# A change to a kernel

A Trainium2 kernel in raw Bass. Each change is traced through the code before it is run; then its result is given, and at the end why.

## The inputs

From the reference program:

~~~python
D_MODEL = 1024
BATCH = 1
SEQ = 128
DEPTH = 1
DEC_BATCH = 1
DEC_SEQ = 512
PAST_LEN = 128
GRID_W = 64
HEAD_DIM = 64
N_HEADS = D_MODEL // 128
N_KV_HEADS = N_HEADS // 4
KV_GROUP = N_HEADS // N_KV_HEADS
ATTN_CH = N_HEADS * HEAD_DIM
KV_CH = N_KV_HEADS * HEAD_DIM
CONV_CH = D_MODEL // 2
CONV_WIDTH = 31
POOL_WINDOWS = (2, 4, 8, 16)
POOL_GROUPS = 4
POOL_CH = D_MODEL // 2
POOL_GROUP_CH = POOL_CH // POOL_GROUPS
FOURIER_HEADS = 4
FOURIER_CH = D_MODEL // 2
FOURIER_HEAD_CH = FOURIER_CH // FOURIER_HEADS
MIX_WIDTH = ATTN_CH + CONV_CH + POOL_CH + FOURIER_CH
IN_COLS = ATTN_CH + 2 * KV_CH + 2 * CONV_CH + POOL_CH + FOURIER_CH
N_EXPERT_GROUPS = 4
EXPERTS_PER_GROUP = 4
N_EXPERTS = N_EXPERT_GROUPS * EXPERTS_PER_GROUP
TOP_K_IN_GROUP = 2
EXPERT_FF = D_MODEL // 4
ROPE_THETA = 10000.0
ROPE_PAIRS_PER_AXIS = HEAD_DIM // 4
Q_BLOCK = 128
EPS = 1e-6
N_MOD = 6
kernel_name = 'hybrid_flow_prefix_trunk_step'
~~~

The reference program's inputs, by name, type and shape:

~~~text
x_prompt: float32 [1, 128, 1024]
x_sample: float32 [1, 512, 1024]
cache_k: float32 [1, 1, 128, 2, 64]
cache_v: float32 [1, 1, 128, 2, 64]
c: float32 [1, 1024]
c_ctx: float32 [1024]
w_ada: float32 [1, 1024, 6144]
b_ada: float32 [1, 6144]
norm_mix: float32 [1, 1024]
norm_ffn: float32 [1, 1024]
w_in: float32 [1, 1024, 2816]
w_out: float32 [1, 2048, 1024]
q_norm: float32 [1, 64]
k_norm: float32 [1, 64]
conv_w: float32 [1, 31, 512]
conv_b: float32 [1, 512]
conv_ln_g: float32 [1, 512]
conv_ln_b: float32 [1, 512]
pool_w: float32 [1, 4, 128, 128]
pool_scale: float32 [1, 512]
router_group_w: float32 [1, 1024, 4]
router_group_b: float32 [1, 4]
router_expert_w: float32 [1, 1024, 16]
router_expert_b: float32 [1, 16]
moe_w_gate: float32 [1, 16, 1024, 256]
moe_w_up: float32 [1, 16, 1024, 256]
moe_w_down: float32 [1, 16, 256, 1024]
final_norm: float32 [1024]
~~~

## The kernel

This version passes the check below. Parts that the changes do not touch are left out, as marked.

~~~python
from contextlib import ExitStack
import numpy as np
import concourse.bass as bass
from concourse import mybir
P = 128
D = 1024
KB = D // P
N_LAT, N_CTX = 512, 128
TOK = N_LAT + N_CTX
TT = TOK // P
LT = N_LAT // P
HEADS, KV, HD = 8, 2, 64
GRP = HEADS // KV
QKV = (HEADS + 2 * KV) * HD
TAPS = 31
HALF = TAPS // 2
CU = HALF + N_LAT + HALF + N_CTX + HALF
CY = N_LAT + HALF + N_CTX
WINDOWS = (2, 4, 8, 16)
PPAD = 8
PU = PPAD + N_LAT + PPAD + N_CTX + PPAD
NE, EPG, NG, FF = 16, 4, 4, 256
CHUNK = 2048
NRAW = 4
# ... lines 25 to 31 left out
HN = N_LAT // 2 + 1
ROW_C, ROW_NMIX, ROW_NFFN, ROW_FIN, ROW_BADA, ROW_CB, ROW_LG, ROW_LB, ROW_PS = 0, 16, 24, 32, 40, 88, 92, 96, 100
N_ROWS = 104
# ... lines 35 to 40 left out
def build(nc, x_prompt, x_sample, cache_k, cache_v, c, c_ctx, w_ada, b_ada, norm_mix, norm_ffn, w_in, w_out,
# ... lines 42 to 47 left out
    MUL, ADD, SUB = ALU.mult, ALU.add, ALU.subtract
    STREAM = [("ada", n) for n in range(6)] + [("w_in", 0), ("ada", 6), ("ada", 7), ("w_in", 1)]
# ... lines 50 to 54 left out
    WO_SLOT = [raw_of % NRAW for raw_of in (STREAM.index(("w_in", N_WIN - 2)), STREAM.index(("dft", 0)), STREAM.index(("w_in", N_WIN - 1)), STREAM.index(("ada", N_ADA - 1)))]
    ATT_SLOT, CX_SLOT = WO_SLOT[2], WO_SLOT[3]
    RAW = 16512
    HL = RAW + 32768
# ... lines 59 to 61 left out
    L = R2 + 40960
# ... lines 63 to 78 left out
    hT = at("hT", [KB, 2, TOK], R1, f32r)
    xs = at("xs", [TT, D], L)
    xn = at("xn", [KB, TOK], R2)
    hf = [at(f"hf{s}", [TOK], R2 + 26912 + 2560 * s) for s in range(2)]
# ... lines 83 to 85 left out
    pool_u = at("pool_u", [4, PU], R2)
# ... lines 87 to 89 left out
    gate_s = [at("gate_s0", [TOK], R2 + 37408), at("gate_s1", [TOK], L + 37888)]
# ... lines 91 to 96 left out
    pool_wt = at("pool_wt", [4, P], HL + 12288)
    fpq = at("fpq", [4, 2, TOK], R1)
# ... lines 99 to 101 left out
    zc = [at(f"zc{b}", [TOK], L + 2560 * b) for b in range(4)]
# ... lines 103 to 106 left out
    mix1 = at("mix1", [KB, 2, TOK], R1, f32r)
    mix2 = at("mix2", [KB, 2, TOK], R2, f32r)
# ... lines 109 to 114 left out
    qc = at("qc", [HEADS, 2, HD], L + 30720, f32r)
    qT = [at(f"qT{s}", [N_LAT], o, f32r) for s, o in enumerate((L + 34816, L + 36864, L + 38912, RAW + 8192 * ATT_SLOT))]
    qT2 = [at(f"qT2{s}", [N_LAT], HL + 24576 + 2048 * s, f32r) for s in range(2)]
    pb = [at(f"pb{s}", [N_LAT], o) for s, o in enumerate([HL + 12288 + 2048 * n for n in range(3)] + [RAW + 8192 * ATT_SLOT + 2048 * n for n in (1, 2, 3)])]
    cx, dn = at("cx", [N_LAT], RAW + 8192 * CX_SLOT), at("dn", [N_LAT], RAW + 8192 * CX_SLOT + 2048)
# ... lines 120 to 129 left out
    lgT = at("lgT", [TOK], L + 5376)
    h2k = [at(f"h2k{t}", [D], o) for t, o in enumerate((HL, HL + 4096, HL + 8192, HL + 12288, HL + 16384))]
    x2T = at("x2T", [KB, TOK], RAW + 12288)
# ... lines 133 to 157 left out
    m_raw = [at(f"m_raw{n}", [CHUNK], o) for n, o in enumerate(M_SLOT)]
    gu_lo = [[at(f"gu_lo{s}{u}", [KB, FF], M_SLOT[3 * s + u], f32r) for u in range(2)] for s in range(SETS)]
    d_lo = [at(f"d_lo{s}", [2, D], M_SLOT[3 * s + 2], f32r) for s in range(SETS)]
    gu_hi = [at(f"gu_hi{q}", [KB, 2 * FF], R, f32r) for q, R in enumerate((RAW, HL))]
# ... lines 162 to 176 left out
    ident, ones = small("ident", [P]), small("ones", [P])
    vec, tapw = small("vec", [N_ROWS]), small("tapw", [TAPS * 4])
# ... lines 179 to 189 left out
    PS = ctx.enter_context(nc.psum_tensor("ps", [P, 4096], f32))
    def pair(n, w=TOK):
        return PS[:, 1024 * n:1024 * n + w]
    def halves(n):
        return PS[:, 1024 * n:1024 * n + 1024].rearrange("p (h x) -> p h x", h=2)[:, :, 0:TOK // 2]
    def bank(n, a=0, b=512):
        return PS[:, 512 * n + a:512 * n + b]
# ... lines 197 to 215 left out
    pm_ps, pm_hi, pm_lo, fm_ps, fm_hi, fm_lo = sems("pm_ps pm_hi pm_lo fm_ps fm_hi fm_lo")
    khi_made, klo_made, v1_made, kT_ps, kT_made = sems("khi_made klo_made v1_made kT_ps kT_made")
    kB_set, qs_hi, qs_lo, qb_ps, qb_made, s_ps, mx_made, tail_made, m_made, st_ps, p_made, pv_step, cx_made = sems(
        "kB_set qs_hi qs_lo qb_ps qb_made s_ps mx_made tail_made m_made st_ps p_made pv_step cx_made")
# ... lines 220 to 235 left out
    wo = w_out[0].rearrange("(k p) n -> p k n", p=P)
    w_g = moe_w_gate[0].rearrange("e (p k) n -> p e k n", p=P)
    w_u = moe_w_up[0].rearrange("e (p k) n -> p e k n", p=P)
    w_d = moe_w_down[0].rearrange("e (f p) n -> p e f n", p=P)
    y_slots = y_rows.rearrange("(p s) n -> p s n", s=NTILE)
    vector_rows = ((ROW_C, c.rearrange("a (r p) -> (a r) p", p=P)),
                   (ROW_C + 8, c_ctx.rearrange("(r p) -> r p", p=P)),
                   (ROW_NMIX, norm_mix.rearrange("a (r p) -> (a r) p", p=P)),
                   (ROW_NFFN, norm_ffn.rearrange("a (r p) -> (a r) p", p=P)),
                   (ROW_FIN, final_norm.rearrange("(r p) -> r p", p=P)),
                   (ROW_BADA, b_ada.rearrange("a (r p) -> (a r) p", p=P)),
                   (ROW_CB, conv_b.rearrange("a (r p) -> (a r) p", p=P)),
                   (ROW_LG, conv_ln_g.rearrange("a (r p) -> (a r) p", p=P)),
                   (ROW_LB, conv_ln_b.rearrange("a (r p) -> (a r) p", p=P)),
                   (ROW_PS, pool_scale.rearrange("a (r p) -> (a r) p", p=P)))
# ... lines 251 to 257 stand in the diff
        s = WO_SLOT[i % NRAW]
        return s, 16 * (len(range(s, len(STREAM), NRAW)) + i // NRAW + 1)
    def wait_raw(eng, what, i):
        s, v = raw_count(STREAM.index((what, i))) if what != "w_out" else wo_count(i)
        eng.wait_ge(raw_in[s], v)
        return raw[s]
    UNITS_OF = [0 if k0 + nk < KB else 2 if what in WIDE else TT for k0, nk, _, _, what, _ in W_IN]
    FIRST_UNIT = [sum(UNITS_OF[:j]) for j in range(N_WIN)]
    N_UNITS = sum(UNITS_OF)
    UNIT_BANK = [0, 2, 4, 0] + [2, 3, 4, 5, 0] + [1, 2, 3, 4, 5] + [0, 2, 4, 0, 2, 4, 0, 2] + [4, 5, 0, 1, 2]
    UNIT_BANKS = [{b, b + 1} if n < 4 or 14 <= n < 22 else {b} for n, b in enumerate(UNIT_BANK)]
    UNIT_WAIT = [max([v + 1 for v in range(u) if UNIT_BANKS[u] & UNIT_BANKS[v]], default=0) for u in range(N_UNITS)]
    def unit_of(what, blk):
        j = [n for n in range(N_WIN) if W_IN[n][4] == what and UNITS_OF[n] and blk - W_IN[n][5] in range(UNITS_OF[n])][0]
        return FIRST_UNIT[j] + blk - W_IN[j][5]
    def wait_lo(eng, j):
        eng.wait_ge(lo_made, j + 1)
    def mixrow(k):
        return mix1[:, k] if k < 4 else mix2[:, k] if k < 8 else mix2[:, k - 8] if k < 12 else mix1[:, k - 8]
# ... lines 277 to 284 left out
    def load_weights(eng, e, q, m):
        at_e = slice(e, e + 1) if isinstance(e, int) else bass.ds(e, 1)
        src = (w_g, w_u, w_d)[m][:, at_e, :, :].rearrange("p a k n -> p (a k) n")
        eng.dma_start(m_raw[3 * q + m][:, :].rearrange("p (k n) -> p k n", k=KB if m < 2 else 2), src).then_inc(m_in[3 * q + m], 16)
    UNITS = HEADS + KV
    def n_keys(u):
        return 5 if u < HEADS else 1
    def key_count(u, kt):
        return 5 * min(u, HEADS) + max(u - HEADS, 0) + kt
    def slot_count(u, t):
        return LT * min(u, HEADS) + max(u - HEADS, 0) + t
    QB = [("q", 0), ("q", 1), ("q", 2), ("m", 0)]
    for u in range(UNITS):
        QB += [("m", u + 1)] * (u + 1 < UNITS) + [("q", u + 3)] * (u + 3 < UNITS)
    def unit_q(u):
        if u < HEADS:
            return [qs[u % 3][:, t, :, :] for t in range(LT)]
        g = u - HEADS
        return [qc[:, GRP * g + h, :, :] for h in (0, 2, 1, 3)]
    block = ctx.enter_context(nc.Block())
    @block.sync
    def _(sp):
        def chunk(n, src, k):
            s = n % NRAW
            sp.dma_start(raw[s][:, :].rearrange("p (k n) -> p k n", k=k), src).then_inc(raw_in[s], 16)
        def slot_free(n):
            if n < NRAW:
                return
            what, i = STREAM[n - NRAW]
            if what == "ada":
                sp.wait_ge(ada_used, i + 1)
            elif what == "w_in":
# ... lines 317 to 324 left out
        for row, src in vector_rows[0:6]:
            sp.dma_start(rows1[row:row + src.shape[0], :], src).then_inc(rows_in, 16)
# ... lines 327 to 329 left out
        for n, (what, i) in enumerate(STREAM):
            slot_free(n)
            if what == "ada":
                chunk(n, wa[:, i % KB:i % KB + 1, i // KB * CHUNK:(i // KB + 1) * CHUNK], 1)
            elif what == "w_in":
# ... lines 335 to 356 left out
        sp.dma_start(pool_wt[:, :, :], pool_w[0].rearrange("g c d -> c g d")).then_inc(poolw_in, 16)
# ... lines 358 to 431 left out
    def _(pe):
# ... lines 433 to 437 left out
        def transposes():
            for k in range(KB):
# ... lines 440 to 443 left out
                for t in range(TT):
                    tr = pe.transpose(pair(k % 3)[:, t * P:(t + 1) * P], xs[:, t, k * P:(k + 1) * P], idc)
                tr.then_inc(xT_ps, 1)
# ... lines 447 to 463 left out
        for b in range(4):
            tr = pe.transpose(bank(5, b * P, (b + 1) * P), a1q[:, b * P:(b + 1) * P], idc)
        tr.then_inc(a1T_ps, 1)
# ... lines 467 to 470 left out
        for j, (k0, nk, _, cols, what, _) in enumerate(W_IN):
# ... lines 472 to 475 left out
            for v in range(2 if what in WIDE else TT):
# ... lines 477 to 479 left out
                for k in range(nk):
# ... lines 481 to 483 left out
                    if what in WIDE:
                        out = halves(UNIT_BANK[u] // 2)
                        wh, wl = hi[:, k, v * P:(v + 1) * P], lo[:, k, v * P:(v + 1) * P]
                        for c in range(2):
                            tok = slice(c * TOK // 2, (c + 1) * TOK // 2)
                            pe.matmul(out[:, c], wh, hT[:, k, 0, tok], start=first, stop=False)
                            pe.matmul(out[:, c], wh, hT[:, k, 1, tok], start=False, stop=False)
                        for c in range(2):
                            tok = slice(c * TOK // 2, (c + 1) * TOK // 2)
# ... lines 493 to 509 left out
        def keys_T(kt):
# ... lines 511 to 513 left out
            if kt >= 2:
                pe.wait_ge(kT_made, kt - 1)
            for n in range(4):
                hl, j = n // 2, n % 2
                tr = pe.transpose(bank(6 + kt % 2, n * P, (n + 1) * P), ks[kt % 2][:, hl, j, :, :].rearrange("p a d -> p (a d)").bitcast(f32), ident[:, :])
            tr.then_inc(kT_ps, 1)
        for h in range(4):
            if h == 3:
                pe.wait_ge(fpq_made, 1)
            out = pair((1 + h) % 3, D).rearrange("p (a n) -> p a n", a=2)
            for t in range(LT):
                chans = fu[:, t, h * P:(h + 1) * P]
                pe.matmul(out[:, 0, 0:HN], chans, table[:, t, 0:HN], start=(t == 0), stop=(t == LT - 1))
                pe.matmul(out[:, 1, 0:HN - 2], chans, table[:, t, HN:N_LAT], start=(t == 0), stop=(t == LT - 1))
            for part in range(2):
                mm = pe.matmul(out[:, part, HN:HN + P], fu[:, LT, h * P:(h + 1) * P], cst[:, C_DPR + part * P:C_DPR + (part + 1) * P], start=True, stop=True)
            mm.then_inc(fpq_ps, 1)
            if h == 0:
                pe.wait_ge(arow_step, 1)
                for g in range(2):
                    for b in range(4):
                        tr = pe.transpose(bank(6 + g, b * P, (b + 1) * P), arow[:, g, b * P:(b + 1) * P], ident[:, :])
                tr.then_inc(arow_step, 1)
# ... lines 537 to 542 stand in the diff
                pe.wait_ge(fm_lo, 1)
            out = pair(FM_PAIR[h])
            for a, b in ((0, N_LAT), (N_LAT, TOK)):
# ... lines 546 to 570 stand in the diff
            if n >= 2:
                pe.wait_ge(mx_made, n - 1)
            if u < HEADS:
                g, q = u // GRP, qT[u % 4][:, t * P:(t + 1) * P]
                if u and t == 0:
                    pe.wait_ge(tail_made, u)
                pe.matmul(bank(2, t * P, (t + 1) * P), q, kH[:, g, 512:640], start=True, stop=True)
                mm = pe.matmul(bank(n % 2), q, kH[:, g, 0:512], start=True, stop=True)
            else:
                g = u - HEADS
                for j in range(GRP):
                    mm = pe.matmul(bank(n % 2, j * P, (j + 1) * P), qT[u % 4][:, j * P:(j + 1) * P], kH[:, g, 640:768], start=True, stop=True)
            mm.then_inc(s_ps, 1)
        def scores_T(u, kt):
            n = key_count(u, kt)
            g, key = (u // GRP, kt * P) if u < HEADS else (u - HEADS, 5 * P)
            if kt == 0:
                pe.wait_ge(qb_made, QB.index(("m", u)) + 1)
            if n >= 2:
                pe.wait_ge(p_made, n - 1)
            pe.matmul(bank(3 + n % 2), kH[:, g, key:key + P], qT[u % 4][:, :], start=True, stop=False)
            pe.matmul(bank(3 + n % 2), kB[:, g, key:key + P], qT2[u % 2][:, :], start=False, stop=True).then_inc(st_ps, 1)
        def values(u, kt):
            n = key_count(u, kt)
            pe.wait_ge(p_made, n + 1)
            if kt == 0 and u >= 2:
                pe.wait_ge(cx_made, u - 1)
            out = bank(6 + u % 2)
            if u < HEADS:
                o = u % 2
                mm = pe.matmul(out, v1[:, kt, u // GRP, o:o + 2, :].rearrange("p a d -> p (a d)"), pb[n % 6][:, :], start=(kt == 0), stop=(kt == 4))
            else:
                for o in range(2):
# ... lines 604 to 621 stand in the diff
                if u + 2 < UNITS and kt < (LT if u + 2 < HEADS else 1):
                    scores(u + 2, kt)
                if kt + 1 < n_keys(u):
                    scores_T(u, kt + 1)
                values(u, kt)
                if kt == 3 and u + 3 < UNITS:
                    to_rows("q", u + 3)
        pe.wait_ge(ones_set, 1)
        pe.wait_ge(conv_made, 4)
        over_channels(pair(0, CY), csum).then_inc(sums_ps, 1)
        def rows_T(t):
            pe.wait_ge(x2_made, TT + t + 1)
            if t == 2 or t == 3:
                pe.wait_ge(x2T_made, t - 1)
            out = pair((2, 3, 2, 3, 0)[t], D)
            for k in range(KB):
                tr = pe.transpose(out[:, k * P:(k + 1) * P], x[:, t, k * P:(k + 1) * P], ident[:, :])
            tr.then_inc(x2T_ps, 1)
        def logits(a, b):
            pe.wait_ge(x2T_made, b)
            for h in range(2):
                for j in range(4):
                    k = 4 * h + j
                    mm = pe.matmul(pair(1)[32 * j:32 * j + 32, a * P:b * P], wrc[:, k, a // LT, :], x2T[:, k, a * P:b * P], start=(h == 0), stop=(h == 1))
# ... lines 646 to 648 left out
        for i in range(N_WO):
            n, cc = i // 4, WO_PART[i % 4]
            if i == 1:
                pe.wait_ge(csq_made, 5)
                over_channels(pair(0, CY), csq[:, 0, :]).then_inc(sums_ps, 1)
# ... lines 654 to 701 left out
        def tokens(i, q, count):
# ... lines 703 to 705 left out
            out = pair(3 if isinstance(i, int) and i == 1 else 0, D)
# ... lines 707 to 709 left out
            for k in range(KB):
                tr = pe.transpose(out[:, k * P:(k + 1) * P], rows[:, k], ident[:, :])
            tr.then_inc(xt_ps, 1)
# ... lines 713 to 723 left out
        def hidden_T(i):
# ... lines 725 to 727 left out
            for f in range(2):
                tr = pe.transpose(bank(4, f * P, (f + 1) * P), hid[:, f * P:(f + 1) * P], ident[:, :])
            tr.then_inc(ht_ps, 1)
# ... lines 731 to 761 left out
    def _(act):
        act.dma_start(cst[:, C_ID:C_ID + P], cst_d[:, C_ID:C_ID + P]).then_inc(cst_in, 16)
        for row, src in vector_rows[6:10]:
            act.dma_start(rows1[row:row + src.shape[0], :], src).then_inc(rows_in, 16)
# ... lines 766 to 768 left out
        act.activation(condT[:, :, :].rearrange("p k c -> p c k"), vec[:, ROW_C:ROW_C + 16].rearrange("p (c k) -> p c k", c=2),
                       ACT.Silu).then_inc(cond_made, 1)
        act.wait_ge(cst_in, 16)
        act.activation(ident[:, :], cst[:, C_ID:C_ID + P], ACT.Copy)
# ... lines 773 to 778 left out
        def split_hi(j):
# ... lines 780 to 784 left out
            act.activation(w_hi[j % 2][:, :], wait_raw(act, "w_in", j)[:, :], ACT.Copy).then_inc(hi_made, 1)
        split_hi(0)
        act.wait_ge(ada_used, KB)
        act.activation(a1q[:, :], bank(6), ACT.Copy).then_inc(a1_made, 1)
        for k in range(KB):
            act.wait_ge(hf_made, k + 1)
            act.activation(hT[:, k, 0, :], hf[k % 2][:, :], ACT.Copy).then_inc(hhi_made, 1)
# ... lines 792 to 794 left out
        for h in range(HEADS + KV):
            src = q_norm if h < HEADS else k_norm
            act.dma_start(qk_gain[:, h * HD:(h + 1) * HD], src[0].partition_broadcast(P)).then_inc(tabs_in, 16)
        act.wait_ge(cleared, 2)
        for j, (k0, nk, col, cols, what, blk0) in enumerate(W_IN):
            if what == "pool" and blk0 == 0:
                act.wait_ge(zlist_in, 32)
            if what == "fu" and UNITS_OF[j]:
                act.wait_ge(qk_made, TT)
            for v in range(UNITS_OF[j]):
                u = FIRST_UNIT[j] + v
                act.wait_ge(unit_ps, u + 1)
                out = halves(UNIT_BANK[u] // 2) if what in WIDE else bank(UNIT_BANK[u], 0, cols)
                blk = blk0 + v
                if what in ("u", "pool"):
                    dst, edge = (cu[:, blk, :], HALF) if what == "u" else (pool_u[:, blk, :], PPAD)
                    act.activation(dst[:, edge:edge + TOK // 2], out[:, 0], ACT.Copy)
                    act.activation(dst[:, edge + TOK // 2:edge + N_LAT], out[:, 1, 0:N_LAT - TOK // 2], ACT.Copy)
                    act.activation(dst[:, 2 * edge + N_LAT:2 * edge + TOK], out[:, 1, N_LAT - TOK // 2:TOK // 2], ACT.Copy).then_inc(unit_out, 1)
                elif what == "gate":
# ... lines 815 to 817 left out
                elif what == "fu":
                    act.activation(fu[:, v, :], out, ACT.Copy).then_inc(unit_out, 1)
                else:
                    act.activation(qkv[:, v, col:col + cols], out, ACT.Copy).then_inc(unit_out, 1)
                if what == "kv":
# ... lines 823 to 826 left out
            if what == "u" and blk0 == 2:
                act.wait_ge(qk_var, 1)
                act.activation(rs_qk[:, :], ss_qk[:, :], ACT.Sqrt).then_inc(qk_rsraw, 1)
        def keys_out(kt):
            act.wait_ge(kT_ps, kt + 1)
            act.activation(kH[:, :, kt * P:(kt + 1) * P], bank(6 + kt % 2, 0, 256).rearrange("p (j s) -> p j s", j=KV), ACT.Copy)
            act.activation(kB[0:HD, :, kt * P:(kt + 1) * P], bank(6 + kt % 2, 256, 512)[0:HD, :].rearrange("p (j s) -> p j s", j=KV), ACT.Copy).then_inc(kT_made, 1)
# ... lines 834 to 836 left out
        def key_high(kt):
# ... lines 838 to 840 left out
            act.activation(ks[kt % 2][:, 0, :, :, :], ksrc.rearrange("p (j d) -> p j d", j=KV).unsqueeze(2).broadcast_to([P, KV, 2, HD]),
                           ACT.Copy).then_inc(khi_made, 1)
        def spectrum(h):
            act.wait_ge(fpq_ps, h + 1)
            got = pair((1 + h) % 3, D).rearrange("p (a n) -> p a n", a=2)
            act.activation(fpq[:, h, 0, 0:HN], got[:, 0, 0:HN], ACT.Copy)
            act.activation(fpq[:, h, 1, 1:HN - 1], got[:, 1, 0:HN - 2], ACT.Copy)
            act.activation(fpq[:, h, 0, HN:N_LAT], got[:, 0, HN - 2:0:-1], ACT.Copy)
            act.activation(fpq[:, h, :, N_LAT:TOK], got[:, :, HN:HN + P], ACT.Copy)
            act.activation(fpq[:, h, 1, HN:N_LAT], got[:, 1, HN - 3::-1], ACT.Copy, scale=-1.0).then_inc(fpq_made, 1)
# ... lines 851 to 854 left out
            spectrum(h)
            if h < 3:
                key_high(2 * h)
                key_high(2 * h + 1)
            if h < 3:
                keys_out(2 * h - 2)
                keys_out(2 * h - 1)
        keys_out(4)
        keys_out(5)
        for kt in range(6):
            vsrc = cv[:, :] if kt == 0 else qkv[:, kt - 1, 640:768]
            act.activation(v1[:, kt, :, 0:3:2, :], vsrc.rearrange("p (j d) -> p j d", j=KV).unsqueeze(2).broadcast_to([P, KV, 2, HD]),
                           ACT.Copy).then_inc(v1_made, 1)
        def queries_hi(u):
            if u >= 3:
                act.wait_ge(qb_ps, QB.index(("m", u - 3)) + 1)
# ... lines 871 to 877 stand in the diff
            if n >= 6:
                act.wait_ge(pv_step, n - 5)
            act.activation(pb[n % 6][:, :], bank(3 + n % 2), ACT.Exp, scale=HD ** -0.5).then_inc(p_made, 1)
        def take_out(u):
            act.wait_ge(pv_step, key_count(u, n_keys(u)))
            if u < HEADS:
                if u % 2 == 0 and u:
                    act.wait_ge(am_lo, u // 2)
                a, b = 64 * (u % 2), 64 * (1 - u % 2)
                act.activation(cx[a:a + 64, :], bank(6 + u % 2)[a:a + 64, :], ACT.Copy)
                act.activation(dn[a:a + 64, :], bank(6 + u % 2)[b:b + 64, :], ACT.Copy).then_inc(cx_made, 1)
            else:
                g = u - HEADS
                for o in range(2):
                    a, b, half = 64 * o, 64 * (1 - o), slice(256 * o, 256 * o + 256)
                    act.activation(cxp[g][a:a + 64, :], bank(6 + u % 2)[a:a + 64, half], ACT.Copy)
                    ins = act.activation(dnp[g][a:a + 64, :], bank(6 + u % 2)[b:b + 64, half], ACT.Copy)
                ins.then_inc(cx_made, 1)
        def attn_hi(e):
            act.wait_ge(cn_made, e + 1)
            if e < 4:
                act.activation(mix1[:, e, 0, 0:N_LAT], cx[:, :], ACT.Copy).then_inc(am_hi, 1)
            else:
                g = e - 4
                act.activation(mix1[:, 2 * g:2 * g + 2, 0, N_LAT:TOK], cxp[g][:, :].rearrange("p (b q) -> p b q", b=2), ACT.Copy).then_inc(am_hi, 1)
        for h in range(4):
            act.wait_ge(fm_ps, h + 1)
# ... lines 905 to 920 stand in the diff
            if u + 3 < HEADS:
                queries_hi(u + 3)
            if u + 1 < UNITS:
                rows_out("m", u + 1)
            if n_keys(u) > 1:
                probs(u, 1)
            if 0 < u < UNITS - 1:
                take_out(u - 1)
            for kt in range(2, n_keys(u)):
                probs(u, kt)
            if u + 3 < UNITS:
                rows_out("q", u + 3)
            if u >= 2 and u % 2 == 0 and u < HEADS:
                attn_hi(u // 2 - 1)
        def wo_split(i):
# ... lines 936 to 946 left out
            act.activation(w_hi[i % 2][:, :], raw[WO_SLOT[i % 4]][:, :], ACT.Copy).then_inc(wo_hi, 1)
# ... lines 948 to 962 left out
        act.activation(ln_r[:, :], ln_r[:, :], ACT.Exp, scale=-0.5).then_inc(ln_raw, 1)
        def silu(blk):
            act.wait_ge(ln_app, blk + 1)
            for a, b, o in ((0, N_LAT, 0), (N_LAT, TOK, HALF)):
                act.activation(zc[blk][:, a:b], cy[:, blk, a + o:b + o], ACT.Silu, bias=vec[:, ROW_LB + blk:ROW_LB + blk + 1],
                               scale=vec[:, ROW_LG + blk:ROW_LG + blk + 1]).then_inc(silu_z, 1)
# ... lines 969 to 971 left out
        for blk in range(4):
            act.activation(mix2[:, 4 + blk, 0, :], zc[blk][:, :], ACT.Copy).then_inc(cmix_hi, 1)
# ... lines 974 to 981 left out
        def rows_out_T(t):
            act.wait_ge(x2T_ps, t + 1)
            act.activation(x2T[:, :, t * P:(t + 1) * P], pair((2, 3, 2, 3, 0)[t], D).rearrange("p (k n) -> p k n", k=KB), ACT.Copy).then_inc(x2T_made, 1)
        def logits_out(n, a, b):
            act.wait_ge(lg_ps, n)
            act.activation(lgT[:, a * P:b * P], pair(1)[:, a * P:b * P], ACT.Copy).then_inc(x2T_made, 1)
# ... lines 988 to 1006 left out
        def gate_up_hi(i, u):
            q, s = hi_set(i), raw_set(i)
            act.wait_ge(m_in[3 * s + u], 16 * set_count(i))
            act.activation(gu_hi[q][:, :, u * FF:(u + 1) * FF], m_raw[3 * s + u][:, :].rearrange("p (k n) -> p k n", k=KB),
                           ACT.Copy).then_inc((g_hi, u_hi)[u], 1)
        def down_hi(i):
            q, s = hi_set(i), raw_set(i)
            act.wait_ge(m_in[3 * s + 2], 16 * set_count(i))
            act.activation(d_hi[q][:, :, :].rearrange("p f n -> p (f n)"), m_raw[3 * s + 2][:, :], ACT.Copy).then_inc(dh_made, 1)
# ... lines 1016 to 1028 left out
        def tokens_hi(i):
            act.wait_ge(xt_ps, i + 1)
            act.activation(xt_h[xt_set(i)][:, :, :].rearrange("p k n -> p (k n)"), pair(3 if isinstance(i, int) and i == 1 else 0, D), ACT.Copy).then_inc(xt_hi, 1)
# ... lines 1032 to 1034 left out
        def hidden_hi(i):
            act.wait_ge(ht_ps, i + 1)
            act.activation(ht_h[hi_set(i)][:, :, :].rearrange("p f n -> p (f n)"), bank(4, 0, FF), ACT.Copy).then_inc(ht_hi, 1)
        def out_rows(i):
# ... lines 1039 to 1042 left out
            elif i >= 2:
                act.wait_ge(y_sent[q], 16 * (i // 2))
            act.activation(ys[q][:, :], pair(3, D), ACT.Copy).then_inc(ys_made, 1)
# ... lines 1046 to 1074 left out
        def scale_first(t):
            act.wait_ge(ya_in[t], 32)
            act.activation(ya[t][:, :], ya[t][:, :], ACT.Copy, scale=gates[:, 0, t:t + 1]).then_inc(ya_scaled, 1)
# ... lines 1078 to 1093 left out
    def _(pool):
        def link(ins, n=[0]):
            ins.then_inc(pool_chain, 1)
# ... lines 1097 to 1102 left out
        pool.memset(pool_u[:, :, :], 0.0).then_inc(cleared, 1)
        pool.wait_ge(hi_made, 6)
        pool.wait_ge(cleared, 2)
        zeros = pool_u[:, :, :].rearrange("p g n -> p (g n)")[:, 0:D]
        pool.dma_start(h2_rows[TOK:TOK + P, :], zeros).then_inc(zlist_in, 16)
        pool.dma_start(y_slots[:, NE:NTILE, :], zeros.unsqueeze(1).broadcast_to([P, N_OV, D])).then_inc(zlist_in, 16)
        pool.wait_ge(tabs_in, 16 * 12)
        for g, w in enumerate(WINDOWS):
            pool.wait_ge(unit_out, unit_of("pool", g) + 1)
            src, have, a, b, s = pool_u[:, g, :], 1, 0, PU, 0
            while have < w:
                dst = pool_t[s][:, :]
                if have == 1:
                    a, b = 1, PU
                    link(pool.tensor_tensor(dst[:, a:b], src[:, a - 1:b - 1], src[:, a:b], ADD))
                else:
                    h = have // 2
                    a, b = a + h, b - h
                    link(pool.tensor_tensor(dst[:, a:b], src[:, a - h:b - h], src[:, a + h:b + h], ADD))
                src, have, s = dst, have * 2, 1 - s
            assert a <= PPAD and b >= PU - PPAD
            for q, (e, left) in enumerate(((PPAD, True), (PPAD + N_LAT, False), (2 * PPAD + N_LAT, True), (2 * PPAD + TOK, False))):
# ... lines 1125 to 1127 left out
                link(pool.tensor_tensor(src[:, e0:e0 + n], src[:, e0:e0 + n], cst[:, col:col + n], MUL))
            mid = slice(PPAD, PU - PPAD)
            link(pool.tensor_scalar(src[:, mid], src[:, mid], 1.0 / w, None, MUL))
            ins = pool.tensor_tensor(pool_u[:, g, mid], src[:, mid], pool_u[:, g, mid], SUB)
            if g < 3:
                link(ins)
        ins.then_inc(pooled_made, 1)
# ... lines 1135 to 1142 left out
        for i in range(1, N_WO):
# ... lines 1144 to 1146 left out
            pool.tensor_tensor(w_lo[i % 2][:, :], raw[WO_SLOT[i % 4]][:, :], w_hi[i % 2][:, :].bitcast(f32), SUB).then_inc(wo_lo, 1)
# ... lines 1148 to 1176 left out
    def _(dve):
        def link(ins, n=[0]):
            ins.then_inc(dve_chain, 1)
# ... lines 1180 to 1192 left out
        link(dve.tensor_copy(vec[:, :], bank(5, 0, N_ROWS)))
# ... lines 1194 to 1200 left out
        for k in range(KB):
            dve.wait_ge(xT_ps, k + 1)
            dve.tensor_copy(xn[:, k, :], pair(k % 3)).then_inc(xn_made, 1)
        def split_lo(j):
            dve.wait_ge(hi_made, j + 1)
            dve.tensor_tensor(w_lo[j % 2][:, :], raw[raw_count(STREAM.index(("w_in", j)))[0]][:, :], w_hi[j % 2][:, :].bitcast(f32), SUB).then_inc(lo_made, 1)
# ... lines 1207 to 1209 left out
        link(dve.tensor_tensor(mods[:, :, :].rearrange("p (j b) c -> p j b c", j=4), per_quad,
                               vec[:, ROW_BADA:ROW_BADA + 16].rearrange("p (j b) -> p j b", j=4).unsqueeze(3).broadcast_to([P, 4, 4, 2]), ADD))
        dve.scalar_tensor_tensor(out=gain1[:, :, :], in0=mods[:, 8:16, :], scalar=1.0,
                                 in1=vec[:, ROW_NMIX:ROW_NMIX + 8].unsqueeze(2).broadcast_to([P, 8, 2]), op0=ADD, op1=MUL).then_inc(gain_made, 1)
        dve.wait_ge(gain_made, 1)
        def modulate(k):
            if k >= 2:
                dve.wait_ge(hlo_made, k - 1)
            for cnd, (a, b) in enumerate(((0, N_LAT), (N_LAT, TOK))):
                ins = dve.tensor_scalar(hf[k % 2][:, a:b], xn[:, k, a:b], gain1[:, k, cnd:cnd + 1], mods[:, k, cnd:cnd + 1], MUL, ADD)
            ins.then_inc(hf_made, 1)
        modulate(0)
        for k in range(KB):
# ... lines 1223 to 1225 left out
            dve.tensor_tensor(hT[:, k, 1, :], hf[k % 2][:, :], hT[:, k, 0, :].bitcast(f32), SUB).then_inc(hlo_made, 1)
        def glu(blk):
            dve.wait_ge(unit_out, unit_of("gate", blk) + 1)
            link(dve.tensor_tensor(cu[:, blk, HALF:HALF + N_LAT], cu[:, blk, HALF:HALF + N_LAT], gate_s[blk % 2][:, 0:N_LAT], MUL))
            dve.tensor_tensor(cu[:, blk, 2 * HALF + N_LAT:2 * HALF + TOK], cu[:, blk, 2 * HALF + N_LAT:2 * HALF + TOK],
                              gate_s[blk % 2][:, N_LAT:TOK], MUL).then_inc(glu_made, 1)
        taps = [(blk, i) for blk in range(4) for i in range(TAPS)]
        def conv(count):
            for _ in range(count):
                blk, i = taps.pop(0)
                w = tapw[:, 4 * i + blk:4 * i + blk + 1]
                if i == 0:
                    dve.wait_ge(glu_made, blk + 1)
                    ins = dve.tensor_scalar(cy[:, blk, :], cu[:, blk, 0:CY], w, vec[:, ROW_CB + blk:ROW_CB + blk + 1], MUL, ADD)
                else:
                    ins = dve.scalar_tensor_tensor(out=cy[:, blk, :], in0=cu[:, blk, i:i + CY], scalar=w, in1=cy[:, blk, :], op0=MUL, op1=ADD)
                if i < TAPS - 1 or blk >= 2:
                    link(ins)
                if i == TAPS - 1 and blk == 2:
                    link(dve.tensor_tensor(csum[:, :], cy[:, 0, :], cy[:, 1, :], ADD))
                if i == TAPS - 1 and blk >= 2:
                    ins = dve.tensor_tensor(csum[:, :], csum[:, :], cy[:, blk, :], ADD)
                if i == TAPS - 1:
                    ins.then_inc(conv_made, 1)
                    dve.wait_ge(conv_made, blk + 1)
# ... lines 1251 to 1255 left out
        def normal_qk(t):
            heads = qkv[:, t, 0:640].rearrange("p (h d) -> p h d", d=HD)
            link(dve.tensor_tensor(heads, heads, rs_qk[:, 10 * t:10 * t + 10].unsqueeze(2).broadcast_to([P, 10, HD]), MUL))
            ins = dve.tensor_tensor(qkv[:, t, 0:640], qkv[:, t, 0:640], qk_gain[:, :], MUL)
            if t == LT:
                ins.then_inc(qk_made, 1)
                return
            link(ins)
# ... lines 1264 to 1275 left out
            link(dve.tensor_tensor(x0, tv[:, 0], tv[:, 1], SUB))
# ... lines 1277 to 1282 left out
        conv(14)
        split_lo(4)
        conv(13)
        split_lo(5)
        conv(15)
        split_lo(6)
        conv(8)
        squares_sum()
        conv(6)
        split_lo(7)
        conv(6)
# ... lines 1294 to 1305 left out
        conv(10)
        split_lo(10)
        conv(2)
        dve.wait_ge(lo_made, N_WIN)
        dve.memset(brow[:, :, :], 0.0).then_inc(cleared, 1)
        conv(6)
# ... lines 1312 to 1315 left out
        for j in range(2):
            ins = dve.scalar_tensor_tensor(out=arow[32 * j:32 * j + 2, 1, :], in0=arow[32 * j:32 * j + 2, 1, :], scalar=1.0, in1=frow[32 * j:32 * j + 2, :], op0=ADD, op1=MUL)
            if j == 0:
                link(ins)
        ins.then_inc(arow_step, 1)
        conv(6)
        dve.wait_ge(arow_step, 2)
        for g in range(2):
            quads = bank(6 + g).rearrange("p (b j y) -> p j b y", b=4, j=4)[:, 2 - 2 * g:4 - 2 * g, :, 0:2]
            ins = dve.tensor_copy(mods[:, 8 * g:8 * g + 8, :].rearrange("p (j b) c -> p j b c", j=2), quads)
        link(ins)
        dve.memset(fpq[:, :, 1, 0:HN:HN - 1], 0.0).then_inc(arow_step, 1)
        for kt in range(6):
# ... lines 1329 to 1332 left out
            for j in range(KV):
                ins = dve.tensor_tensor(ks[kt % 2][:, 1, j, :, :], k2[:, j:j + 1, :].broadcast_to([P, 2, HD]),
                                        ks[kt % 2][:, 0, j, :, :].bitcast(f32), SUB)
            ins.then_inc(klo_made, 1)
            conv(1)
        conv(2)
        def queries_lo(u):
            dve.wait_ge(qs_hi, u + 1 if u < 3 else u + 2)
            dve.tensor_tensor(qs[u % 3][:, :, 1, :], qkv[:, 0:LT, u * HD:(u + 1) * HD], qs[u % 3][:, :, 0, :].bitcast(f32), SUB).then_inc(qs_lo, 1)
        def row_max(u, t):
            n = slot_count(u, t)
            dve.wait_ge(s_ps, n + 1)
            if u >= HEADS:
                dve.tensor_reduce(ss_qk[:, 4 * u:4 * u + 4], bank(n % 2).rearrange("p (j s) -> p j s", j=GRP), AX.X, ALU.max).then_inc(mx_made, 1)
                dve.wait_ge(mx_made, n + 1)
                negated(u)
                return
            dve.tensor_reduce(ss_qk[:, 4 * u + t:4 * u + t + 1], bank(n % 2), AX.X, ALU.max).then_inc(mx_made, 1)
            if t == LT - 1:
                dve.tensor_reduce(rs_qk[:, 4 * u:4 * u + 4], bank(2).rearrange("p (t s) -> p t s", t=LT), AX.X, ALU.max).then_inc(tail_made, 1)
                dve.wait_ge(mx_made, n + 1)
                dve.wait_ge(tail_made, u + 1)
                link(dve.tensor_tensor(ss_qk[:, 4 * u:4 * u + 4], ss_qk[:, 4 * u:4 * u + 4], rs_qk[:, 4 * u:4 * u + 4], ALU.max))
                negated(u)
        def negated(u):
            m = ss_qk[:, 4 * u:4 * u + 4]
            if u < HEADS:
                m, hi, lo = m.unsqueeze(2), qs[u % 3][:, :, 1, 0:1], qs[u % 3][:, :, 1, 1:2]
            else:
                m = m.rearrange("p (o b) -> p o b", o=2).unsqueeze(3)
                rows = qc[:, GRP * (u - HEADS):GRP * (u - HEADS) + GRP, 1, 0:2].rearrange("p (b o) x -> p o b x", o=2)
                hi, lo = rows[:, :, :, 0:1], rows[:, :, :, 1:2]
            link(dve.tensor_scalar(hi, m, -1.0, None, MUL))
            dve.scalar_tensor_tensor(out=lo, in0=m, scalar=-1.0, in1=hi.bitcast(f32), op0=MUL, op1=SUB).then_inc(m_made, 1)
        def width(e):
            return N_LAT if e < 4 else 256
# ... lines 1369 to 1375 left out
            c, d = (cx, dn) if e < 4 else (cxp[e - 4], dnp[e - 4])
            dve.tensor_tensor(c[:, :], c[:, :], d[:, :], MUL).then_inc(cn_made, 1)
        def attn_lo(e):
            dve.wait_ge(am_hi, e + 1)
            if e < 4:
                hi, lo, src = mix1[:, e, 0, 0:N_LAT], mix1[:, e, 1, 0:N_LAT], cx[:, :]
            else:
                g = e - 4
                hi, lo = (mix1[:, 2 * g:2 * g + 2, hl, N_LAT:TOK] for hl in range(2))
                src = cxp[g][:, :].rearrange("p (b q) -> p b q", b=2)
            dve.tensor_tensor(lo, src, hi.bitcast(f32), SUB).then_inc(am_lo, 1)
        for h in range(4):
            dve.wait_ge(fm_hi, h + 1)
            dve.tensor_tensor(mix1[:, 4 + h, 1, :], pair(FM_PAIR[h]), mix1[:, 4 + h, 0, :].bitcast(f32), SUB).then_inc(fm_lo, 1)
            if h < 3:
# ... lines 1391 to 1405 stand in the diff
            if u + 3 < HEADS:
                queries_lo(u + 3)
            if turns:
                row_max(u + 2, 0)
            if e >= 0:
                inverse(e, 0)
            if turns > 1:
                row_max(u + 2, 1)
            if e >= 0:
                inverse(e, 1)
            if turns > 1:
                row_max(u + 2, 2)
            if 0 <= e < 3:
                normal(e)
            if turns > 1:
# ... lines 1421 to 1427 stand in the diff
        normal(3)
        dve.wait_ge(sums_ps, 1)
        dve.wait_ge(out_sent, 32)
        link(dve.tensor_scalar(ln_v[:, :], pair(0, CY), -1.0 / 512, None, MUL))
        for blk in range(4):
            dve.tensor_tensor(cy[:, blk, :], cy[:, blk, :], ln_v[:, :], ADD).then_inc(mean_read, 1)
        attn_lo(3)
        inverse(4, 0)
        inverse(4, 1)
        normal(4)
        for blk in range(1, 4):
            dve.wait_ge(csq_made, blk + 1)
            ins = dve.tensor_tensor(csq[:, 0, :], csq[:, 0, :], csq[:, blk, :], ADD)
            if blk < 3:
                link(ins)
        ins.then_inc(csq_made, 1)
# ... lines 1444 to 1450 left out
        dve.tensor_scalar(ln_v[:, :], pair(0, CY), 1.0 / 512, EPS, MUL, ADD).then_inc(lnv_made, 1)
# ... lines 1452 to 1456 left out
        for blk in range(4):
            dve.wait_ge(cmix_hi, blk + 1)
            dve.tensor_tensor(mix2[:, 4 + blk, 1, :], zc[blk][:, :], mix2[:, 4 + blk, 0, :].bitcast(f32), SUB).then_inc(cmix_lo, 1)
# ... lines 1460 to 1519 left out
        dve.tensor_tensor(ge4[:, :, :], gl, wide(gm), SUB).then_inc(gsub_made, 1)
# ... lines 1521 to 1529 left out
        dve.tensor_tensor(pe2[:, :], m2[:, :], m1[:, :], SUB).then_inc(gsub_made, 1)
# ... lines 1531 to 1562 left out
        link(dve.tensor_tensor(row_no[:, :, :], rt[:, R_TID:R_TID + TT].unsqueeze(1).broadcast_to([P, 2, TT]), lane[:, :, :], SUB))
# ... lines 1564 to 1571 left out
        def overflow():
# ... lines 1573 to 1579 left out
            for n, d in enumerate((1, 2, 4, 8)):
# ... lines 1581 to 1583 left out
            link(dve.tensor_tensor(c1[:, :], ov_incl, n_ov[:, :], SUB))
            link(dve.scalar_tensor_tensor(out=c1[:, :], in0=c1[:, :], scalar=float(NE - 1), in1=rt[:, R_E:R_E + NE], op0=ADD, op1=SUB))
# ... lines 1586 to 1613 left out
        def gate_up_lo(i, u):
            q, s = hi_set(i), raw_set(i)
            dve.wait_ge((g_hi, u_hi)[u], i + 1)
            dve.tensor_tensor(gu_lo[s][u][:, :, :], m_raw[3 * s + u][:, :].rearrange("p (k n) -> p k n", k=KB),
                              gu_hi[q][:, :, u * FF:(u + 1) * FF].bitcast(f32), SUB).then_inc(gu_split, 1)
        def tokens_lo(i):
            q = xt_set(i)
            dve.wait_ge(xt_hi, i + 1)
            dve.tensor_tensor(xt_l[q][:, :, :].rearrange("p k n -> p (k n)"), pair(3 if isinstance(i, int) and i == 1 else 0, D),
                              xt_h[q][:, :, :].rearrange("p k n -> p (k n)").bitcast(f32), SUB).then_inc(xt_lo, 1)
# ... lines 1624 to 1626 left out
        def hidden_lo(i):
            q = hi_set(i)
            dve.wait_ge(ht_hi, i + 1)
            dve.tensor_tensor(ht_l[q][:, :, :].rearrange("p f n -> p (f n)"), bank(4, 0, FF),
                              ht_h[q][:, :, :].rearrange("p f n -> p (f n)").bitcast(f32), SUB).then_inc(ht_lo, 1)
        def down_lo(i):
            q, s = hi_set(i), raw_set(i)
            dve.wait_ge(dh_made, i + 1)
            dve.tensor_tensor(d_lo[s][:, :, :].rearrange("p f n -> p (f n)"), m_raw[3 * s + 2][:, :],
                              d_hi[q][:, :, :].rearrange("p f n -> p (f n)").bitcast(f32), SUB).then_inc(dl_made, 1)
# ... lines 1637 to 1692 left out
def constants():
# ... lines 1694 to 1701 left out
    for g, w in enumerate(WINDOWS):
        n = w // 2
        for q in range(4):
            length = N_LAT if q < 2 else N_CTX
# ... lines 1706 to 1712 left out
    rt[:, R_TID:R_TID + TT] = p[:, None] + P * np.arange(TT) - TOK
    rt[:, R_TRASH] = TOK + p
# ... lines 1715 to 1717 left out
    n = np.arange(N_LAT)
# ... lines 1719 to 1721 left out
    th = 2 * np.pi * (np.outer(n, n) % N_LAT) / N_LAT
    scale = 1.0 / np.sqrt(N_LAT * P)
    dft = np.concatenate([np.cos(th[:, 0:HN]) * scale, np.sin(th[:, 1:HN - 1]) * scale], axis=1).astype(np.float32)
# ... lines 1725 to 1729 left out
_OUTS = [(1, N_CTX, D), (1, N_LAT, D), (1, 1, N_CTX, KV, HD), (1, 1, N_CTX, KV, HD)]
def kernel(**inputs):
# ... lines 1732 to 1740 left out
    for i, shape in enumerate(_OUTS):
        args.append(nc.dram_tensor(f"out_{i}_dram", shape, mybir.dt.float32, kind="ExternalOutput").ap())
    for name, shape, dt in (("mod_rows", (2, 4 * D), mybir.dt.float32), ("h2_rows", (TOK + P, D), mybir.dt.float32),
# ... lines 1744 to 1748 left out
~~~

## The check

Each version is built for the chip and then run in the instruction-level simulator with its race detector on. The run must end, and the outputs must be finite and agree with the reference within bounds. A version can fail by a data race, a semaphore race, a deadlock, NaN or inf, wrong values, a read of memory that it has not written, or a refusal by the build. The simulator fills memory that was never written with NaN and refuses most reads of bytes that still belong to an earlier tile. The race detector takes semaphore waits and drains, with what follows from them, as order. Queue order serves between TensorE's matmuls and transposes, except in the row-tile case below; on another engine it does not order a compute instruction's write after an earlier compute instruction's read, whatever the distance. It also counts as data races, when nothing orders them, two engines on one PSUM bank and 32-partition quadrant, reads included; two matmuls from different row tiles of one tiling mode into one bank and quadrant; and two Pool instructions in which different Q7 cores both read or both write the same 16 partitions, the cores being counted from each operand's start partition. A wait on an engine's compute instruction covers its earlier compute instructions. Most reads of SBUF or PSUM bytes last written under another tensor's name are refused, padding included.

## Change 1, to the kernel above

~~~diff
--- before.py
+++ after.py
@@ -251,7 +251,8 @@
     N_WO = 8
     WO_PART = (2, 3, 0, 1)
     FM_PAIR = (0, 2, 1, 0)
-    PM_PAIR = (2, 1, 0, 3)
+    PM_BANK = (3, 4, 6, 7)
+    ROWS_BANK = (6, 7, 2)
     def raw_count(n):
         return n % NRAW, 16 * (n // NRAW + 1)
     def wo_count(i):
@@ -537,6 +538,19 @@
             else:
                 keys_T(2 * h - 2)
                 keys_T(2 * h - 1)
+        def to_rows(what, u):
+            n = QB.index((what, u))
+            if n == 0:
+                pe.wait_ge(kT_made, 6)
+            elif n == 2:
+                pe.wait_ge(fm_lo, 3)
+            elif n > 3:
+                pe.wait_ge(qb_made, n)
+            pe.wait_ge(qs_lo, (u if u < 3 else u + 1) + 1 if u < HEADS else 4) if what == "q" else pe.wait_ge(m_made, u + 1)
+            b = ROWS_BANK[n] if n < 3 else 5
+            for j, q in enumerate(unit_q(u)):
+                tr = pe.transpose(bank(b, j * P, (j + 1) * P), q.rearrange("p a d -> p (a d)").bitcast(f32), ident[:, :])
+            tr.then_inc(qb_ps, 1)
         for h in range(4):
             pe.wait_ge(fpq_made, (3, 3, 4, 4)[h])
             if h == 3:
@@ -546,25 +560,19 @@
                 pe.matmul(out[:, a:b], cst[:, C_DCH:C_DCH + P], fpq[:, h, 0, a:b], start=True, stop=False)
                 mm = pe.matmul(out[:, a:b], cst[:, C_DCH + P:C_DCH + 2 * P], fpq[:, h, 1, a:b], start=False, stop=True)
             mm.then_inc(fm_ps, 1)
+            if h == 2:
+                to_rows("q", 0)
+        to_rows("q", 1)
+        to_rows("q", 2)
         pe.wait_ge(poolw_in, 16)
         pe.wait_ge(pooled_made, 1)
         for g in range(4):
-            if g < 3:
-                pe.wait_ge(fm_lo, g + 2)
-            else:
-                pe.wait_ge(kT_made, 6)
-            out = pair(PM_PAIR[g])
-            pe.matmul(out[:, 0:N_LAT], pool_wt[:, g, :], pool_u[:, g, PPAD:PPAD + N_LAT], start=True, stop=True)
-            pe.matmul(out[:, N_LAT:TOK], pool_wt[:, g, :], pool_u[:, g, 2 * PPAD + N_LAT:2 * PPAD + TOK], start=True, stop=True).then_inc(pm_ps, 1)
-        pe.wait_ge(pm_lo, 1)
-        def to_rows(what, u):
-            n = QB.index((what, u))
-            if n:
-                pe.wait_ge(qb_made, n)
-            pe.wait_ge(qs_lo, (u if u < 3 else u + 1) + 1 if u < HEADS else 4) if what == "q" else pe.wait_ge(m_made, u + 1)
-            for j, q in enumerate(unit_q(u)):
-                tr = pe.transpose(bank(5, j * P, (j + 1) * P), q.rearrange("p a d -> p (a d)").bitcast(f32), ident[:, :])
-            tr.then_inc(qb_ps, 1)
+            if g == 0:
+                pe.wait_ge(fm_lo, 3)
+            if g >= 2:
+                pe.wait_ge(qb_made, g - 1)
+            pe.matmul(bank(PM_BANK[g]), pool_wt[:, g, :], pool_u[:, g, PPAD:PPAD + N_LAT], start=True, stop=True)
+            pe.matmul(bank(5, g * P, (g + 1) * P), pool_wt[:, g, :], pool_u[:, g, 2 * PPAD + N_LAT:2 * PPAD + TOK], start=True, stop=True).then_inc(pm_ps, 1)
         def scores(u, t):
             n = slot_count(u, t)
             pe.wait_ge(qb_made, QB.index(("q", u)) + 1)
@@ -604,18 +612,21 @@
                     half = slice(o * 256, (o + 1) * 256)
                     mm = pe.matmul(out[:, half], v1[:, 5, u - HEADS, o:o + 2, :].rearrange("p a d -> p (a d)"), pb[n % 6][:, half], start=True, stop=True)
             mm.then_inc(pv_step, 1)
-        for u in range(3):
-            to_rows("q", u)
-        pe.wait_ge(pm_lo, 3)
-        for u in range(2):
-            for t in range(LT):
-                scores(u, t)
+        pe.wait_ge(fm_lo, 4)
+        pe.wait_ge(qb_made, 3)
+        for t in range(LT):
+            scores(0, t)
+        scores(1, 0)
+        scores(1, 1)
         pe.wait_ge(v1_made, 6)
         pe.wait_ge(kB_set, 2)
         pe.wait_ge(pm_lo, 4)
         to_rows("m", 0)
         for u in range(UNITS):
             scores_T(u, 0)
+            if u == 0:
+                scores(1, 2)
+                scores(1, 3)
             if u + 1 < UNITS:
                 to_rows("m", u + 1)
             for kt in range(n_keys(u)):
@@ -871,7 +882,8 @@
             act.activation(qs[u % 3][:, :, 0, :], qkv[:, 0:LT, u * HD:(u + 1) * HD], ACT.Copy).then_inc(qs_hi, 1)
         def rows_out(what, u):
             act.wait_ge(qb_ps, QB.index((what, u)) + 1)
-            act.activation((qT[u % 4] if what == "q" else qT2[u % 2])[:, :], bank(5), ACT.Copy).then_inc(qb_made, 1)
+            n = QB.index((what, u))
+            act.activation((qT[u % 4] if what == "q" else qT2[u % 2])[:, :], bank(ROWS_BANK[n] if n < 3 else 5), ACT.Copy).then_inc(qb_made, 1)
         def probs(u, kt):
             n = key_count(u, kt)
             act.wait_ge(st_ps, n + 1)
@@ -905,16 +917,17 @@
             act.activation(mix1[:, 4 + h, 0, :], pair(FM_PAIR[h]), ACT.Copy).then_inc(fm_hi, 1)
             if h < 3:
                 queries_hi(h)
+            if h == 2:
+                rows_out("q", 0)
+        rows_out("q", 1)
+        rows_out("q", 2)
         act.wait_ge(pooled_made, 1)
         act.activation(qc[:, :, 0, :], qkv[:, LT, 0:512].rearrange("p (h d) -> p h d", h=HEADS), ACT.Copy).then_inc(qs_hi, 1)
+        act.wait_ge(pm_ps, 4)
         for g in range(4):
-            act.wait_ge(pm_ps, g + 1)
-            if g == 0:
-                act.wait_ge(pm_ps, 4)
-            act.activation(mix2[:, g, 0, :], pair(PM_PAIR[g]), ACT.Copy, scale=vec[:, ROW_PS + g:ROW_PS + g + 1]).then_inc(pm_hi, 1)
+            act.activation(mix2[:, g, 0, 0:N_LAT], bank(PM_BANK[g]), ACT.Copy, scale=vec[:, ROW_PS + g:ROW_PS + g + 1])
+            act.activation(mix2[:, g, 0, N_LAT:TOK], bank(5, g * P, (g + 1) * P), ACT.Copy, scale=vec[:, ROW_PS + g:ROW_PS + g + 1]).then_inc(pm_hi, 1)
         act.wait_ge(rows_sent, 64)
-        for u in range(3):
-            rows_out("q", u)
         rows_out("m", 0)
         for u in range(UNITS):
             probs(u, 0)
@@ -1391,15 +1404,17 @@
                 queries_lo(h)
         dve.wait_ge(qs_hi, 4)
         dve.tensor_tensor(qc[:, :, 1, :], qkv[:, LT, 0:512].rearrange("p (h d) -> p h d", h=HEADS), qc[:, :, 0, :].bitcast(f32), SUB).then_inc(qs_lo, 1)
-        conv(2)
+        conv(3)
+        for t in range(LT):
+            row_max(0, t)
         for g in range(4):
             dve.wait_ge(pm_hi, g + 1)
-            dve.scalar_tensor_tensor(out=mix2[:, g, 1, :], in0=pair(PM_PAIR[g]), scalar=vec[:, ROW_PS + g:ROW_PS + g + 1],
-                                     in1=mix2[:, g, 0, :].bitcast(f32), op0=MUL, op1=SUB).then_inc(pm_lo, 1)
-        conv(4)
-        for u in range(2):
-            for t in range(LT):
-                row_max(u, t)
+            for (a, b), src in (((0, N_LAT), bank(PM_BANK[g])), ((N_LAT, TOK), bank(5, g * P, (g + 1) * P))):
+                ins = dve.scalar_tensor_tensor(out=mix2[:, g, 1, a:b], in0=src, scalar=vec[:, ROW_PS + g:ROW_PS + g + 1],
+                                               in1=mix2[:, g, 0, a:b].bitcast(f32), op0=MUL, op1=SUB)
+            ins.then_inc(pm_lo, 1)
+        for t in range(LT):
+            row_max(1, t)
         for u in range(UNITS):
             e = u // 2 - 1 if u % 2 == 0 else -1
             turns = 0 if u + 2 >= UNITS else LT if u + 2 < HEADS else 1
@@ -1421,7 +1436,7 @@
                 row_max(u + 2, 3)
             if 0 <= e < 3:
                 attn_lo(e)
-            conv(min(len(taps), 3))
+            conv(min(len(taps), 3) if u < 8 else len(taps))
         dve.wait_ge(wo_hi, 1)
         dve.wait_ge(pv_step, key_count(UNITS, 0))
         dve.tensor_tensor(w_lo[0][:, :], raw[WO_SLOT[0]][:, :], w_hi[0][:, :].bitcast(f32), SUB).then_inc(wo_lo, 1)
~~~

### Trace

1. The hunks in order.
- Constants: `PM_PAIR` goes; `PM_BANK = (3, 4, 6, 7)` and `ROWS_BANK = (6, 7, 2)` come.
- PE: `to_rows` moves before the Fourier loop, with waits by n. `("q", 0)` is issued after Fourier h == 2, `("q", 1)` and `("q", 2)` after the loop.
- PE pool matmuls: latent part in banks 3, 4, 6, 7, context part in bank 5 columns g*128. The `pm_lo` 1 and 3 waits go.
- PE scores: unit 0 and slots (1,0), (1,1) come before the `pm_lo` 4 wait; (1,2), (1,3) come after `scores_T(0, 0)`.
- ACT: `rows_out` for the three q units moves ahead of the pool copies and reads `ROWS_BANK`; pool copies split in two.
- DVE: `conv(3)`, row_max(0), pool lows, row_max(1); the end conv takes the rest when u >= 8.

2. Banks of the Fourier loop. `FM_PAIR = (0, 2, 1, 0)`, with `pair(n)` starting at column 1024n, gives banks 0-1, 4-5, 2-3, 0-1. h=3 waits for `fm_lo` 1 before reusing pair 0. The 640 columns occupy all of the first bank and 128 columns of the second.

3. `to_rows("q", 0)` writes bank 6, n == 0. Earlier users of bank 6 are `keys_T` for even kt and the arow transposes. It waits `kT_made` 6: kt=4 used bank 6 and kt=5 bank 7, each read by ACT in `keys_out`, whose last activation increments `kT_made`. Arow quads are read by DVE from banks 6, 7 before `arow_step` rises to 3; DVE's key lows follow that in its order, and `klo_made` precedes the keys. Does `pair(3)` serve earlier for spectra? `pair((1+h)%3)` is 1, 2, 0, 1, so no. Closed.

4. `("q", 1)` writes bank 7, n == 1, with no bank wait of its own, but PE has passed `kT_made` 6. It waits `qs_lo` 2. `("q", 2)` writes bank 2, n == 2, and waits `fm_lo` 3: the h=2 result in banks 2-3 has been read by ACT (fm_hi 3, awaited by DVE) and DVE (fm_lo 3). `qs_lo` 3 is `queries_lo(2)`. Closed.

5. Can the start of the chain deadlock? PE after fm h=2 waits `qs_lo` 1. `queries_lo(0)` runs on DVE after `fm_lo` 1 and needs `qs_hi` 1, issued by ACT after fm_hi 1. ACT h=2: fm_hi, `queries_hi(2)`, `rows_out("q", 0)` waiting `qb_ps` 1. That needs PE `to_rows` 0, then `qs_lo` 1, both available. Then ACT h=3 waits `fm_ps` 4, and PE h=3 needs `fm_lo` 1 and `fpq_made` 4. `fpq_made` 4 is from `spectrum(3)`, before the ACT Fourier loop. No cycle. DVE h=3 waits `fm_hi` 4.

6. `rows_out` destinations. `qT[0..2]` lie at L+34816, L+36864 and L+38912; `qT[3]` is RAW-based and is first written later. Before, these writes came after `act.wait_ge(rows_sent, 64)` and `pooled_made`. Who used those bytes before? `gate_s[1] = at("gate_s1", [TOK], L + 37888)` spans L+37888 to L+40448, overlapping qT1 (L+36864 to 38912) and qT2's q slot (L+38912 to 40960). Its last reader is DVE glu(3), long before fm; `fm_lo` and then `qs_lo` on DVE follow, and ACT reaches the rows by `qb_ps`, which follows `qs_lo`. That closes gate_s1. `xs` at L spans 20480 bytes, far below 34816.

7. Are Pool buffers there? `pool_t` is used by Pool until `pooled_made`, and its address is among omitted lines. The old order had ACT waiting `pooled_made` before `rows_out`; now the three `rows_out` run before it. Likewise `qc` at L+30720 to 34816 is still written after `act.wait_ge(pooled_made, 1)`. Each pool_t buffer has PU = 8+512+8+128+8 = 664 columns, 2656 bytes; two need 5312. The `qc` write keeps that wait, at least for itself. If pool_t were at L+30720 or so, two buffers end at L+36032 and would overlap qT0. The layout line is left out, so the overlap cannot be established; gate_s0 lies at R2+37408 and ends at R2+39968, and gate_s1 starts at L+37888, which leaves the content of L+30720 to 37888 unknown.

8. `rows_sent` 64: which bytes does it protect? ACT waited for it before `rows_out`, and it now comes before `rows_out("m", 0)`. qT2 lies at HL+24576 and pb at HL+12288 and RAW slots. The change keeps the wait ahead of those. `arow`/`brow` addresses are among omitted lines. pool_wt at HL+12288 spans 2048 bytes and meets pb0; `probs(0, 0)` follows `st_ps` 1, which PE issues after its pool matmuls, and a wait covers earlier PE work. Closed for pb0.

9. Pool matmul banks. g=0 writes bank 3 and bank 5 columns 0-127 after `fm_lo` 3: banks 2-3 and 4-5 of fm h=2 and h=1 have been read. g=1 writes bank 4, covered by the same wait. g=2 writes bank 6 and waits `qb_made` 1, which is `rows_out("q", 0)` reading bank 6. g=3 writes bank 7 and waits `qb_made` 2, `rows_out("q", 1)`. Bank 5: the ACT and DVE fm readers of h=1 are done. PE writes four columns blocks of bank 5 while ACT reads? ACT waits `pm_ps` 4 before any read, so no bank conflict. `start=True` clears bits only, and each group is a single matmul, so cleared bits do no harm.

10. ACT against DVE on bank 5. ACT's g loop reads bank 5 at g=0, increments `pm_hi` 1, then reads `bank(PM_BANK[1])` and bank 5 columns 128-255. DVE after `pm_hi` 1 reads bank 3 and then bank 5 columns 0-127. Both engines read one bank and the same quadrants. Does anything order ACT's bank 5 read for g=1 with DVE's for g=0? ACT's wait list in the loop is empty: `act.wait_ge(pm_ps, 4)` stands once before it. DVE's loop waits only `dve.wait_ge(pm_hi, g + 1)`. DVE's g=0 bank 5 read therefore needs ACT only through g=0, and ACT's g=1, 2, 3 bank 5 reads wait for nothing from DVE. The check counts two engines on one PSUM bank and quadrant, reads included, and the Trainium skill's PSUM page states that ScalarE-read with VectorE-read collides even at disjoint columns.

11. Could something else order them? DVE before the loop runs `row_max(0, t)` for t in 0..3, waiting `s_ps` 1 to 4. `s_ps` comes from scores(0, t) on PE, after `pe.wait_ge(fm_lo, 4)` and `qb_made` 3, in turn after the pool matmuls. None of these follows ACT's pool copies: `qb_made` 3 is ACT's last rows_out before them. So DVE's `row_max(0, 3)` may end before or after ACT's copies, with no edge. In timing, ACT could finish its eight copies while DVE does its four `row_max` calls, but after that only `pm_hi` waits tie the two. DVE at g=3 does wait `pm_hi` 4, yet its g=0 bank 5 read precedes that wait. The pair (ACT g=3 bank 5 read, DVE g=0 bank 5 read) is unordered by semaphores.

12. Was the old version free of this? Old pairs 2, 1, 0, 3 were distinct per g, so ACT g+1 and DVE g used different banks. The new packing shares bank 5 among all four g, which is the new fact.

13. Scores against remaining reads. scores(0, t) writes bank 2 and banks 0/1. Bank 2 was read by `rows_out("q", 2)`, covered by `qb_made` 3; banks 0-1 by `fm_lo` 4. `scores(1, 0)` waits `tail_made` 1, which DVE's row_max(0, 3) gives before its pool lows. (1,0) is n=4 and waits `mx_made` 3; (1,1) n=5 waits 4. Then (1,2) n=6 waits `mx_made` 5, from row_max(1, 0), after the pool lows, which need only `pm_hi`. `scores_T(0, 0)` writes bank 3 after `pm_lo` 4, and needs `qb_made` 4 from `rows_out("m", 0)`. That needs `m_made` 1, made by row_max(0, 3). No cycle. `to_rows("m", 0)` into bank 5 follows `pm_lo` 4, closed.

14. Conv count: earlier 2+4 then 3 per unit, ten units; now 3, with `len(taps)` at u >= 8 draining the remainder. The total stays 124, so `conv_made` 4 is reached. `mix2` split columns cover 0:512 and 512:640, matching TOK.

15. Weighing. The riskiest unproved item, pool_t against qT, rests on omitted lines. The printed lines show a certain missing edge: ACT reads bank 5 for g=1..3 and DVE reads bank 5 for g=0, same quadrants, no wait between. Whether the detector reports it depends on whether it goes by ordering or by overlap in time; it takes waits and drains as order, so the unordered pair is a race on any schedule. The forecast is a data race on PSUM bank 5.

Verdict before the run: it fails with a data race (chance of passing: 10 in 100).

### Result

The version failed with a data race.

~~~text
PsumBankConflict: PSUM bank conflict (core 0): DVE READ(ps) and the earlier Activation READ(ps) both use PSUM bank 5, partitions 0-31, and nothing orders them: the earlier instruction is Activation instruction #158 and engine DVE is only synchronized with Activation instructions through #152.
Prior Instruction I-4350 : ACT Activation out=[dt.float32r@mix2_97_set+4352:[[10240, 128], [1, 128]]] in=[dt.float32@ps_set+2944:[[4096, 128], [1, 128]], 0, dt.float32@vec_238_set+103:[[104, 128], [1, 1]], 0] func=ActivationFunctionType.Copy  update:S[pm_hi]++1
Current Instruction I-5764 : DVE TensorScalarPtr out=[dt.float32r@mix2_97_set+1152:[[10240, 128], [1, 128]]] in=[dt.float32@ps_set+2560:[[4096, 128], [1, 128]], dt.float32@vec_238_set+100:[[104, 128], [1, 1]], dt.float32@mix2_97_set+512:[[10240, 128], [1, 128]]] op0=AluOpType.mult reverse0=False op1=AluOpType.subtract reverse1=False apply_transpose=False is_tensor_scalar_addr=False is_scalar_tensor_tensor=True is_tensor_tensor_scan=False negate_second_output=False  update:S[pm_lo]++1
~~~

## Trying a fix

Step 10 found it: Activation #158 is the g=3 context copy (ps+2944, bank 5 column 384), DVE's g=0 low reads ps+2560, and `pm_hi` 1 synchronizes only through #152. A repair must put all four copies before DVE's first bank 5 read; waiting for `pm_hi` 4 does.

~~~diff
--- before.py
+++ after.py
@@ -1408,6 +1408,6 @@
         for t in range(LT):
             row_max(0, t)
+        dve.wait_ge(pm_hi, 4)
         for g in range(4):
-            dve.wait_ge(pm_hi, g + 1)
             for (a, b), src in (((0, N_LAT), bank(PM_BANK[g])), ((N_LAT, TOK), bank(5, g * P, (g + 1) * P))):
                 ins = dve.scalar_tensor_tensor(out=mix2[:, g, 1, a:b], in0=src, scalar=vec[:, ROW_PS + g:ROW_PS + g + 1],
~~~

All ACT pool copies now precede every DVE pool low. ACT's next bank 5 read, `rows_out("m", 0)`, follows `qb_ps` 4, which PE raises only after `pm_lo` 4. The copies need `pm_ps` 4 and nothing from the lows, so no cycle arises. The failing run had passed the early `qT` writes, which speaks against a `pool_t` overlap. The main risk left is a later fault in left-out lines, such as in what `rows_sent` protects or in the moved conv turns. Chance of passing: 85 in 100.

The patched version passed the check.

The run confirms that the `pm_hi` 4 wait orders the bank 5 reads, and it shows no second fault; the patched version was not run on a chip. The patch cures the fault. The word "must" above is too strict: a wait of ACT for `pm_lo` before each later context copy would also order the bank 5 reads. The patch gives up the overlap of DVE's reads of banks 3, 4 and 6 with ACT's later copies, which needed no such wait; the read of bank 7 waited for `pm_hi` 4 already. Splitting both engines' loops into latent and context parts, with the full wait before the context reads, would keep that overlap.

## Why change 1 failed

The deciding rule is stated by the check and by the Trainium skill's PSUM page: two engines on one bank and quadrant must be ordered, even read against read at disjoint columns. Before the change, `PM_PAIR` gave each g its own two banks, so one `pm_hi` step per g was enough.

A chip can be harmed: that page reports `PSUM_COLLISION`, status 1004 and mostly wrong data for colliding ScalarE and VectorE reads. Whether the streams meet in time here was not run.

The trace in hindsight. The forecast was right, and by the real cause. Steps 10 to 12 decided it and hold: step 10 saw the missing edge, step 11 ruled out other semaphores, and step 12 found what the old banks had protected.

Step 3's list of the earlier users of bank 6 is incomplete: ACT also copies `bank(6)` into `a1q`. That copy comes before `keys_out` in ACT's program, so the wait for `kT_made` 6 covers it and the step's conclusion stands. Step 6 misnames the slot at L+38912, which is `qT[2]`; `qT2` lies at HL+24576.

Step 7's doubt, `pool_t` against `qT`, rested on left-out lines. The patched version keeps the three early `rows_out` calls, so its pass closes that doubt for the check. Step 14's total does not depend on the other conv counts, since the calls at u >= 8 take `len(taps)`, whatever remains. Step 13's absence of a cycle is borne out by the pass.

To carry over. When results that had separate PSUM banks are packed into one bank and two engines read them in a per-item pipeline, check each reader against the other engine's later items too, because disjoint columns do not separate reads of one bank and quadrant.
